# A change to a kernel

A Trainium2 kernel in raw Bass. Each change is traced through the code before it is run; then its result is given, and at the end why.

## The inputs

From the reference program:

~~~python
D_MODEL = 1024
BATCH = 1
SEQ = 256
DEPTH = 2
N_A = DEPTH // 2
N_B = DEPTH - N_A
N_META = 16
POOL_WINDOWS = (2, 4, 8, 16)
N_POOL_GROUPS = len(POOL_WINDOWS)
POOL_GROUP_DIM = D_MODEL // N_POOL_GROUPS
MAX_WINDOW = max(POOL_WINDOWS)
N_HEADS = 8
QK_NOPE_DIM = 128
QK_ROPE_DIM = 64
V_HEAD_DIM = 128
Q_LORA_RANK = 384
KV_LORA_RANK = 256
ROPE_THETA = 10000.0
ATTN_SCALE = (QK_NOPE_DIM + QK_ROPE_DIM) ** -0.5
Q_BLOCK = 128
N_EXPERT_GROUPS = 4
EXPERTS_PER_GROUP = 8
N_EXPERTS = N_EXPERT_GROUPS * EXPERTS_PER_GROUP
TOP_K_IN_GROUP = 2
D_EXPERT = 256
MOE_GROUP_ROWS = 256
RMS_EPS = 1e-6
NEG_INF = -1e30
D_FF = 2816
NORM_EPS = 1e-6
NSA_HEADS = 8
NSA_KV_HEADS = 2
NSA_GROUP = NSA_HEADS // NSA_KV_HEADS
NSA_HEAD_DIM = 64
CMP_BLOCK = 32
CMP_STRIDE = 16
SEL_BLOCK = 64
SEL_TOPK = 16
WINDOW = 512
FORCE_SCORE = 1e4
SSD_HEADS = 16
SSD_HEAD_DIM = 64
SSD_D_INNER = SSD_HEADS * SSD_HEAD_DIM
SSD_GROUPS = 2
SSD_STATE = 128
SSD_CONV = 4
SSD_CHUNK = 128
SSD_NORM_EPS = 1e-5
def setup_inputs(seed=0):
    out = dict(first_inputs(seed))
    for name, value in second_inputs(seed + 1).items():
        if name != "x":
            out[name + "_2"] = value
    return out
def setup_inputs(seed=0):
    import zlib
    import numpy as np
    out = dict(_drawn_inputs(seed))
    spreads = {}
    factors = {'b_q_norm': 3.362,
     'router_g_bias': 3.202,
     'a_cmp_pe_k_2': 191.128,
     'a_cmp_pe_v_2': 8.0,
     'c_w1_2': 8.0,
     'c_w2_2': 8.0,
     'c_ln_b_2': 5.739,
     'c_k_k_2': 7.438}
    for name, (base, spread) in spreads.items():
        noise = np.random.default_rng([zlib.crc32(name.encode()), seed]).standard_normal(out[name].shape)
        drawn = base * np.exp(spread * noise) if base else spread * noise
        out[name] = __import__('jax').numpy.asarray(drawn.astype(out[name].dtype))
    for name, factor in factors.items():
        out[name] = (out[name] * factor).astype(out[name].dtype)
    return out
~~~

## The kernel

This version passes the check below. Parts that the changes do not touch are left out, as marked.

~~~python
import math
from contextlib import ExitStack
import numpy as np
import concourse.bass as bass
from concourse import mybir
F32 = mybir.dt.float32
F32R = mybir.dt.float32r
ALU = mybir.AluOpType
ACT = mybir.ActivationFunctionType
AX = mybir.AxisListType.X
P = 128
D = 1024
KT = D // P
SEQ = 256
N_META = 16
L1 = SEQ + N_META
Q_TILES_1 = [(0, 128), (128, 128), (256, 16)]
NEG = -1e30
EPS = [1e-6, 1e-5, 64e-5, 4e-6]
# ... lines 20 to 30 left out
N_EXP = N_GROUPS * PER_GROUP
TURNS = N_EXP // 4
D_EXP = 256
# ... lines 34 to 38 left out
HD = 64
CMP_BLOCK = 32
# ... lines 41 to 58 left out
C_ID, C_ONE, C_CAUSAL, C_TRI, C_ROT, C_HEAD = 0, 128, 256, 384, 512, 640
# ... lines 60 to 112 left out
UNIT = 2048
# ... lines 114 to 147 left out
    gu = np.concatenate([g, u], axis=2)
# ... lines 149 to 153 left out
    gu = np.concatenate([g, u], axis=4)
    dn = np.asarray(down).reshape(TURNS, 4, D_EXP // P, P, 2, 512).transpose(0, 4, 2, 3, 1, 5)
# ... lines 156 to 164 left out
    first = [np.concatenate([i[f"a_cmp_w1_{kind}_2"][0].reshape(CMP_BLOCK, HD, HD).transpose(1, 0, 2).reshape(HD, -1)] * 2) for kind in "kv"]
# ... lines 166 to 226 left out
    for layer in range(2):
# ... lines 228 to 251 left out
        self.sem = nc.alloc_semaphore(name)
# ... lines 253 to 256 left out
    def at(self, n):
        return self.sem, self.base + n
    def one(self):
        self.given += 1
        return self.sem, 1
# ... lines 262 to 271 left out
        self.units, at = [], {}
# ... lines 273 to 286 left out
        self.slot, self.before, self.turn = [], [], []
# ... lines 288 to 302 left out
    def free(self, u, at):
        self.freed_by[u] = at
    def arrived(self, u):
        return self.loaded[self.slot[u]], 16 * self.turn[u]
    def buf(self, u):
        _, _, rows, n = self.units[u]
        if self.slot[u] < SLOTS:
            return self.W[0:rows, self.slot[u], 0:n]
        if self.slot[u] < SLOTS + EXTRA:
            return self.extra[0:rows, self.slot[u] - SLOTS, 0:n]
        return self.borrowed[self.slot[u] - SLOTS - EXTRA][0][0:rows, 0:n]
# ... lines 314 to 335 left out
        self.sq = nc.alloc_sbuf_tensor("sq", [P, KT, L1], F32)
        self.rs = nc.alloc_sbuf_tensor("rs", [P, 2, L1], F32)
# ... lines 338 to 340 left out
        self.ps = nc.alloc_psum_tensor("ps", [P, 8, 512], F32)
        self.small = nc.alloc_sbuf_tensor("small", [P, 8], F32)
        self.eps = nc.alloc_sbuf_tensor("eps", [P, len(EPS)], F32)
        self.dve_step, self.act_step = Signal(nc, "dve_step"), Signal(nc, "act_step")
    def sig(self, name):
        if name not in self.signals:
            self.signals[name] = self.spare.pop() if self.spare else Signal(self.nc, name)
        return self.signals[name].begin()
# ... lines 349 to 356 left out
    def con(self, at, n=P):
        return self.cst[:, at:at + n]
    def col(self, name, i=0, n=1):
        at = VEC_AT[name] + i
        return self.vec[:, at:at + n]
def link(eng, signal, instruction):
    instruction.then_inc(*signal.one())
    eng.wait_ge(*signal.now())
# ... lines 365 to 367 left out
        self.name, self.x, self.store, self.T, self.token_tiles, self.by, self.after, self.onto = name, x, store, T, tiles, by, after, onto
# ... lines 369 to 377 left out
        self.K, self.group = K, group
        self.loads = [(g, b) for g in group for b in range(len(g.loads))]
    def run(self, before, banks=8):
        K, nc, S = self.K, self.K.nc, self.K.stream
        made = K.sig("lin_made")
        stored = {"vector": K.sig("lin_stored_v"), "scalar": K.sig("lin_stored_s")}
        units = [S.take(g.name, b) for g, b in self.loads]
# ... lines 385 to 447 left out
def pool_mixer(K):
    nc, I, S = K.nc, K.ins, K.stream
    gt = KT // POOL_G
    band_unit, w_unit = S.take("pool_band"), S.take("pool_w")
    with ExitStack() as ctx:
# ... lines 453 to 465 left out
        eps_set, squared_a, squared_v, rooted, inverse = (K.sig(n) for n in ("eps_set", "squared", "squared_v", "rooted", "inverse"))
        scaled, mixed, stored_a, stored_v, made = (K.sig(n) for n in ("scaled", "mixed", "tile_stored_a", "tile_stored", "tile_made"))
# ... lines 468 to 513 left out
        def _(act):
            eps = K.eps[:, EPS.index(1e-6):EPS.index(1e-6) + 1]
# ... lines 516 to 553 left out
            def add(g):
                for m in range(g * gt, (g + 1) * gt):
                    dve.wait_ge(*made.at(m + 1))
                    nc.vector.scalar_tensor_tensor(out=K.h[:, m], in0=K.ps[:, m, 0:L1], scalar=K.col("a_scale", m),
                                                   in1=K.h[:, m], op0=ALU.mult, op1=ALU.add)
# ... lines 559 to 567 left out
def first_of(dve, K, mask, score, top):
    nc, n = K.nc, mask.shape[2]
    iota = K.con(C_IOTA + 8 - n, n).rearrange("p (a n) -> p a n", a=1).to_broadcast([P, 3, n])
    link(dve, K.dve_step, nc.vector.tensor_tensor(score, mask, iota, ALU.mult))
# ... lines 572 to 577 stand in the diff
        def sb(name, shape, dt=F32):
            return ctx.enter_context(nc.sbuf_tensor(f"{name}_{layer}", shape, dt))
        gate, pos = sb("gate", [P, 3, N_EXP]), sb("pos", [P, 3, N_EXP])
        count = sb("count", [1, 1], mybir.dt.int32)
        xh, xl, xr = sb("xh", [P, 2, D], F32R), sb("xl", [P, 2, D], F32R), sb("xr", [REST, D], F32R)
        small = sb("small", [P, 3, 64])
        S.extra = sb("w_extra", [P, EXTRA, UNIT])
        counted, placed, priced = K.sig("counted"), K.sig("pos_ready"), K.sig("gates_ready")
        x_taken, xl_made = K.sig("x_taken"), K.sig("xl_made")
        routing = route(K, layer, ctx, gain, small, gate, pos, count, (xh, xl, xr), counted, placed, priced, x_taken, xl_made)
        flat = lambda buf: buf[:].rearrange("p k t -> p (k t)")
        S.borrowed = [(flat(K.sq), routing["squares_read"])]
        gu_done, dn_done = K.sig("experts_gu_done"), K.sig("experts_dn_done")
        gu, dn = {}, {}
        for what, j in MOE_ORDER:
            u = S.take(f"moe_{what}_{layer}", j)
            if what == "gu":
                gu[j] = u
                S.free(u, gu_done.at(j + 1))
# ... lines 597 to 604 stand in the diff
            S.advance(sp)
        @block.tensor
        def _(pe):
# ... lines 608 to 614 stand in the diff
                in_slots["tensor"](pe)
        @block.scalar
        def _(act):
# ... lines 618 to 624 stand in the diff
                in_slots["scalar"](act)
        @block.vector
# ... lines 627 to 636 left out
        S.extra, S.borrowed = None, []
def route(K, layer, ctx, gain, small, gate, pos, count, x, counted, placed, priced, x_taken, xl_made):
    nc, S_ = K.nc, K.stream
    nr = N_GROUPS + N_EXP
    xh, xl, xr = x
# ... lines 642 to 645 left out
    bias = S_.buf(unit)[:, KT * 64:]
# ... lines 647 to 649 left out
    scaled, squared, summed, rooted = K.sig("scaled"), K.sig("squared"), K.sig("summed"), K.sig("rooted")
# ... lines 651 to 707 left out
        eps = EPS.index(1e-6)
# ... lines 709 to 723 left out
    def vector(dve, build_first):
# ... lines 725 to 727 left out
        S = lambda a, b: small[:, :, a:b]
# ... lines 729 to 765 left out
        def low(half):
# ... lines 767 to 790 left out
        do(v.tensor_tensor(S(24, 32), S(48, 56), S(62, 63).to_broadcast([P, 3, 8]), ALU.mult))
        do(v.tensor_tensor(S(32, 40), S(32, 40), S(24, 32), ALU.add))
# ... lines 793 to 799 stand in the diff
    def sb(name, shape, dt=F32):
        return ctx.enter_context(nc.sbuf_tensor(f"{name}_{layer}", shape, dt))
    sel, selr = sb("sel", [P, 2, 2, P], F32R), sb("sel_rest", [REST, 2, P], F32R)
    of_quad, gate_of = sb("slot_gates", [P, 4]), sb("slot_gate", [P, 2, 1])
    xg = sb("xg", [P, 2, KT, P])
    spread = sb("spread", [P, 2, L1], F32R)
    sil, hid = sb("slot_sil", [P, 2, D_EXP]), sb("slot_hid", [P, 2, D_EXP])
    hidT = sb("slot_hidT", [P, 2, ET, P])
    yt = sb("slot_y", [P, 2, D], F32R)
    s = lambda name: Signal(nc, f"slot_{name}_{layer}")
    sel_made, gate_ready, x_made, xg_a, xg_v = s("sel"), s("gated"), s("x_made"), s("xg_a"), s("xg_v")
    spread_made, spread_taken = s("spread"), s("spread_out")
# ... lines 812 to 839 stand in the diff
            for t, (t0, tn) in enumerate(Q_TILES_1):
                mm = nc.tensor.matmul(K.ps[:, 3, 288:292], onehot[t], gate[0:tn, t, 4 * i:4 * i + 4], start=t == 0, stop=t == 2)
            mm.then_inc(spread_made.sem, 1)
        def gate_up(i, ks):
            for k in ks:
                pe.wait_ge(*S.arrived(gu[KT * i + k]))
                w = S.buf(gu[KT * i + k])
                for j in range(4):
                    R = slice(j * CAP, (j + 1) * CAP)
                    mm = nc.tensor.matmul(K.ps[R, i % 2, :], xg[:, i % 2, k, R], w[:, j * 512:(j + 1) * 512],
                                          start=k == 0, stop=k == KT - 1, tile_position=(0, j * CAP))
# ... lines 851 to 857 stand in the diff
        def down(i):
# ... lines 859 to 872 left out
        def by_token(i, ms):
            pe.wait_ge(y_split.sem, 2 * i + 1 + ms[0] // 4)
            pe.wait_ge(spread_taken.sem, i + 1)
            for m in ms:
                if KT * i + m >= 2:
                    pe.wait_ge(added.sem, KT * i + m - 1)
# ... lines 879 to 923 stand in the diff
                nc.scalar.activation(sil[:, (i - 1) % 2], K.ps[:, (i - 1) % 2, 0:D_EXP], ACT.Silu).then_inc(silu_made.sem, 1)
                for half in range(2):
                    act.wait_ge(*dn_done.at(4 * i - 2 + 2 * half))
                    if i >= 2:
                        act.wait_ge(back.sem, KT * (i - 2) + 4 * half + 4)
# ... lines 929 to 940 stand in the diff
        column = lambda ap, tn: ap.rearrange("p (e a) -> p e a", a=1).to_broadcast([tn, 4, CAP])
        def choose(i):
            if i >= 2:
                dve.wait_ge(spread_made.sem, i - 1)
# ... lines 945 to 950 left out
            last.then_inc(sel_made.sem, 1)
        def price(i):
            dve.wait_ge(spread_taken.sem, i + 1)
            v.tensor_tensor(of_quad[:], of_quad[:], K.con(C_QUAD, 4), ALU.mult).then_inc(gate_ready.sem, 1)
            dve.wait_ge(gate_ready.sem, 2 * i + 1)
# ... lines 956 to 962 stand in the diff
            dve.wait_ge(y_taken.sem, 2 * i + 1 + half)
            v.tensor_tensor(yt[:, 1, at], K.ps[:, 4 + half], yt[:, 0, at], ALU.subtract).then_inc(y_split.sem, 1)
        if first:
# ... lines 966 to 972 stand in the diff
                dve.wait_ge(silu_made.sem, i)
                v.scalar_tensor_tensor(out=hid[:, (i - 1) % 2], in0=sil[:, (i - 1) % 2], scalar=gate_of[:, (i - 1) % 2],
                                       in1=K.ps[:, (i - 1) % 2, D_EXP:2 * D_EXP], op0=ALU.mult, op1=ALU.mult).then_inc(hid_made.sem, 1)
                dve.wait_ge(hid_turned.sem, i)
                v.tensor_copy(hidT[:, (i - 1) % 2], K.ps[:, 2, 0:ET * P].rearrange("p (m c) -> p m c", m=ET)).then_inc(hidT_made.sem, 1)
# ... lines 978 to 981 left out
            if i:
# ... lines 983 to 985 left out
                for m in range(KT):
                    if (i, m) == (TURNS, 4):
# ... lines 988 to 997 stand in the diff
        return ctx.enter_context(nc.sbuf_tensor(f"{name}_{layer}", shape, F32))
# ... lines 999 to 1001 left out
    hid, sil = [tiles[ET * j:ET * (j + 1)] for j in range(4)], tiles[4 * ET:5 * ET]
# ... lines 1003 to 1005 left out
    silu_made, gated = sg("silu_made"), sg("gated")
    gate_up_ready = lambda i, j: (gu_made.sem, 3 * i + j + 1) if j < 3 else gu_done.at(KT * (i + 1))
# ... lines 1008 to 1014 stand in the diff
            mm = nc.tensor.transpose(K.ps[0:N_EXP, 7, t0:t0 + tn], gate[0:tn, i], K.cst[0:tn, C_ID:C_ID + tn])
        mm.then_inc(turned.sem, 1)
        pe.wait_ge(copied.sem, 1)
        def gate_up(i, j):
# ... lines 1019 to 1034 left out
        for n, (i, half, j, m) in enumerate(downs):
# ... lines 1036 to 1041 left out
            for k in range(ET):
# ... lines 1043 to 1046 left out
                if n % 16 == 15:
                    mm.then_inc(dn_done.sem, 1)
            if n % 16 < 15:
                mm.then_inc(d_made.sem, 1)
    def scalar(act):
        for e in range(N_EXP):
            act.wait_ge(*gate_up_ready(*divmod(e, 4)))
# ... lines 1054 to 1060 stand in the diff
            last = nc.vector.tensor_tensor(K.xn[:, k], K.xn[:, k], K.ps[:, 6, 0:L1], ALU.mult)
        last.then_inc(copied.sem, 1)
        def hidden(e):
            dve.wait_ge(gate_spread.sem, e + 1)
            dve.wait_ge(*gate_up_ready(*divmod(e, 4)))
            for m in range(ET):
                dve.wait_ge(silu_made.sem, ET * e + m + 1)
                nc.vector.tensor_tensor(sil[m], sil[m], K.ps[:, 7, 0:L1], ALU.mult).then_inc(gated.sem, 1)
                dve.wait_ge(gated.sem, ET * e + m + 1)
                nc.vector.tensor_tensor(hid[e % 4][m], sil[m], K.ps[:, 2 + m, 0:L1], ALU.mult).then_inc(hid_made.sem, 1)
        for n, (i, half, j, m) in enumerate(downs):
# ... lines 1072 to 1106 left out
def project_heads(K, oT):
    nc, S = K.nc, K.stream
    parts, half_unit, n = 3, UNIT // 2, KT // 2
    with ExitStack() as ctx:
# ... lines 1111 to 1114 left out
        units = [S.take("b_w_o", u) for u in range(n)]
        x_high, x_split, w_high, w_split, made = K.sig("x_high"), K.sig("x_split"), K.sig("w_high"), K.sig("w_split"), K.sig("lin_made")
# ... lines 1117 to 1154 left out
            def remainder(u, j):
                dve.wait_ge(*w_high.at(2 * u + j + 1))
                nc.vector.tensor_tensor(wl[:, u % parts, halves[j]], S.buf(units[u])[:, halves[j]], wh[:, u % parts, halves[j]],
                                        ALU.subtract).then_inc(*w_split.one())
# ... lines 1159 to 1179 left out
    nc, S = K.nc, K.stream
    units = [("head", h) for h in range(4)] + [("tail", 0)] + [("head", h) for h in range(4, 8)] + [("tail", 1)]
# ... lines 1182 to 1197 left out
        rs = K.rs[:, 1]
# ... lines 1199 to 1201 left out
        hk_made, hq_made, sq_made, summed, rooted = K.sig("hk_made"), K.sig("hq_made"), K.sig("squared"), K.sig("summed"), K.sig("rooted")
# ... lines 1203 to 1227 left out
            def down(unit_pair, m, x, bank):
                u, at, wide = unit_pair[m // 2], m % 2 * P, (256, P)[m // 2]
                pe.wait_ge(*S.arrived(u))
                for k in range(KT):
                    if x is hk and m == 0:
                        pe.wait_ge(*hk_made.at(k + 1))
                    mm = nc.tensor.matmul(K.ps[:, bank, 0:L1], S.buf(u)[:, k * wide + at:k * wide + at + P], x[:, k], start=k == 0, stop=k == KT - 1)
                return mm
# ... lines 1236 to 1478 left out
    def __init__(self, K, gain, factor, rows_at=4):
        self.K, self.gain, self.grow, self.rows_at = K, gain, factor ** -2, rows_at
        K.posts += 1
        sig = lambda name: K.sig(f"post_{name}_{K.posts % 2}")
# ... lines 1483 to 1492 left out
        nc, K = self.K.nc, self.K
# ... lines 1494 to 1499 left out
    def scalar(self, act):
        nc, K = self.K.nc, self.K
        eps = EPS.index(self.grow * 1e-6)
        for t in range(2):
            act.wait_ge(*self.made.at(t + 1))
            link(act, K.act_step, nc.scalar.activation(self.junk[:, t].rearrange("p (b n) -> p b n", b=2), self.bank(t), ACT.Square, accum_out=self.ss[:, 0, t:t + 1]))
            nc.scalar.activation(self.ss[:, 1, t:t + 1], self.ss[:, 0, t:t + 1], ACT.Sqrt, bias=K.eps[:, eps:eps + 1],
                                 scale=self.grow / D).then_inc(*self.squared.one())
            act.wait_ge(*self.inverse.at(t + 1))
            nc.scalar.activation(self.y[:, t, 512:], self.bank(t)[:, 1], ACT.Copy, scale=self.ss[:, 2, t:t + 1]).then_inc(*self.scaled_a.one())
    def vector(self, dve):
        nc, K = self.K.nc, self.K
        for t in range(2):
            dve.wait_ge(*self.squared.at(t + 1))
            nc.vector.reciprocal(self.ss[:, 2, t:t + 1], self.ss[:, 1, t:t + 1]).then_inc(*self.inverse.one())
            dve.wait_ge(*self.inverse.at(t + 1))
            nc.vector.tensor_scalar(self.y[:, t, 0:512], self.bank(t)[:, 0], self.ss[:, 2, t:t + 1], None, ALU.mult).then_inc(*self.scaled_v.one())
    def update(self, dve, k):
        nc, K = self.K.nc, self.K
# ... lines 1519 to 1523 left out
        self.K, self.post, self.free_at = K, post, post.rows_at
# ... lines 1525 to 1528 left out
    def tensor(self, pe):
        self.post.turn(pe, 1)
    def scalar(self, act):
        pass
# ... lines 1533 to 1538 left out
    def vector(self, dve, k):
        self.post.update(dve, k)
class AfterExperts:
    def __init__(self, K):
        self.K, self.free_at = K, 0
        self.squared_a, self.squared_v, self.summed = K.sig("norm_squared"), K.sig("norm_squared_v"), K.sig("norm_summed")
        self.rooted, self.inverse, self.made = K.sig("norm_rooted"), K.sig("norm_inverse"), K.sig("x_made")
# ... lines 1546 to 1550 left out
    def tensor(self, pe):
        K, nc = self.K, self.K.nc
        for k in range(KT):
            pe.wait_ge(*(self.squared_a, self.squared_v)[k % 2].at(k // 2 + 1))
            mm = nc.tensor.matmul(K.ps[:, 7, 0:L1], K.con(C_ONE), K.sq[:, k], start=k == 0, stop=k == KT - 1)
        mm.then_inc(*self.summed.one())
    def scalar(self, act):
        K, nc = self.K, self.K.nc
        for k in range(0, KT, 2):
            nc.scalar.activation(K.sq[:, k], K.h[:, k], ACT.Square).then_inc(*self.squared_a.one())
        act.wait_ge(*self.summed.at(1))
        nc.scalar.activation(K.rs[:, 0], K.ps[:, 7, 0:L1], ACT.Sqrt, bias=K.eps[:, 0:1], scale=1.0 / D).then_inc(*self.rooted.one())
    def gpsimd(self, pool):
        K, nc = self.K, self.K.nc
# ... lines 1565 to 1570 left out
        K, nc = self.K, self.K.nc
# ... lines 1572 to 1575 left out
    def vector(self, dve, k):
        K, nc = self.K, self.K.nc
        nc.vector.scalar_tensor_tensor(out=K.xn[:, k, 0:SEQ], in0=K.h[:, k, N_META:], scalar=K.col("final_norm", k), in1=K.rs[:, 1, N_META:],
                                       op0=ALU.mult, op1=ALU.mult).then_inc(*self.made.one())
class NormAfterPost:
    def __init__(self, K, post, gain, X):
        self.K, self.post, self.gain, self.X = K, post, gain, X
        self.squared, self.summed, self.rooted = K.sig("norm_squared"), K.sig("norm_summed"), K.sig("norm_rooted")
        self.inverse, self.made = K.sig("norm_inverse"), K.sig("x_made")
    def total(self):
        return self.K.ps[:, self.post.rows_at, 0:SEQ]
    def tensor(self, pe):
        K, nc = self.K, self.K.nc
        self.post.turn(pe, 1)
        for k in range(KT):
            pe.wait_ge(*self.squared.at(k + 1))
            mm = nc.tensor.matmul(self.total(), K.con(C_ONE), self.X[:, k], start=k == 0, stop=k == KT - 1)
        mm.then_inc(*self.summed.one())
    def scalar(self, act):
        K, nc = self.K, self.K.nc
        for k in range(KT):
            act.wait_ge(*self.post.updated.at(k + 1))
            nc.scalar.activation(self.X[:, k], K.h[:, k, 0:SEQ], ACT.Square).then_inc(*self.squared.one())
        act.wait_ge(*self.summed.at(1))
        nc.scalar.activation(K.rs[:, 0, 0:SEQ], self.total(), ACT.Sqrt, bias=K.eps[:, 0:1], scale=1.0 / D).then_inc(*self.rooted.one())
    def root(self, dve):
        K, nc = self.K, self.K.nc
# ... lines 1603 to 1608 left out
        K, nc = self.K, self.K.nc
        nc.vector.scalar_tensor_tensor(out=self.X[:, k], in0=K.h[:, k, 0:SEQ], scalar=self.gain[:, k:k + 1], in1=K.rs[:, 1, 0:SEQ],
                                       op0=ALU.mult, op1=ALU.mult).then_inc(*self.made.one())
    def vector(self, dve):
        self.root(dve)
        for k in range(KT):
            self.make(dve, k)
def ffn(K, name, g_in, g_out, entry):
    nc, S = K.nc, K.stream
    n_down = FF_T // 2
    parts = 4
    half_unit = UNIT // 2
    gate_at, down_at = entry.free_at, 4 - entry.free_at
    with ExitStack() as ctx:
        def sb(label, shape, dt=F32):
            return ctx.enter_context(nc.sbuf_tensor(f"{label}_{K.next()}", shape, dt))
        high, low = sb("ffn_wh", [P, parts, UNIT], F32R), sb("ffn_wl", [P, parts, UNIT], F32R)
# ... lines 1626 to 1628 left out
        part_low, z = sb("ffn_part_low", [P, 2, SEQ]), sb("ffn_z", [P, 2, 2, SEQ])
        sil, hid = sb("ffn_sil", [P, 2, SEQ]), sb("ffn_hid", [P, 2, SEQ])
        sq = K.sq[:, :, 0:SEQ]
# ... lines 1632 to 1647 stand in the diff
        @block.sync
        def _(sp):
            S.advance(sp)
        @block.tensor
        def _(pe):
            tile = lambda a, k: slice((a * KT + k) * P, (a * KT + k + 1) * P)
            def by_high(b, s, a, k):
                return nc.tensor.matmul(pair_of(b)[:, a], high[:, s, tile(a, k)], X[:, k], start=k == 0, stop=False)
# ... lines 1656 to 1681 stand in the diff
                    first, final = u == 0 and k == 0, u == n_down - 1 and k == 1
                    tok = slice(t * P, (t + 1) * P)
                    for half in range(2):
                        w = slice(k * D + half * 512, k * D + (half + 1) * 512)
                        out = K.ps[:, down_at + 2 * t + half, :]
                        nc.tensor.matmul(out, hidh[:, f, tok], high[:, s, w], start=first, stop=False)
                        nc.tensor.matmul(out, hidh[:, f, tok], low[:, s, w], start=False, stop=False)
# ... lines 1689 to 1702 stand in the diff
                if n < last - 1:
                    for t in range(2):
                        mm = down(i, n % parts, t)
                    mm.then_inc(*unit_done.one())
                    continue
# ... lines 1708 to 1714 stand in the diff
            post.turn(pe, 0)
        @block.scalar
        def _(act):
            def round_unit(n, part=None):
                act.wait_ge(*S.arrived(units[n]))
                if n >= parts:
                    act.wait_ge(*unit_done.at(n - parts + 1))
                at = slice(0, UNIT) if part is None else slice(part * half_unit, (part + 1) * half_unit)
                nc.scalar.copy(high[:, n % parts, at], S.buf(units[n])[:, at]).then_inc(*w_high.one())
            def round_tokens(k):
                act.wait_ge(*entry.ready(k))
                nc.scalar.activation(XH[:, k], entry.src(k), ACT.Copy, scale=g_in[:, k:k + 1]).then_inc(*x_high.one())
# ... lines 1727 to 1731 left out
                    round_unit(k // 3, (1, 0, 1)[k // 2])
            for j in range(2):
# ... lines 1734 to 1762 stand in the diff
                    pool.wait_ge(*summed.at(j))
                nc.gpsimd.tensor_tensor(sq[:, 0:w], sq[:, 0:w], sq[:, w:2 * w], ALU.add).then_inc(*summed.one())
            entry.gpsimd(pool)
        @block.vector
        def _(dve):
            def split_tokens(k):
                dve.wait_ge(*x_high.at(k + 1))
# ... lines 1770 to 1784 stand in the diff
                if b >= 8:
                    dve.wait_ge(*unit_done.at(order["dn", (b - 8) // 2] + 1))
                dve.wait_ge(*silu_made.at(b + 1))
                nc.vector.tensor_tensor(hid[:, b % 2], sil[:, b % 2], z[:, b % 2, 1], ALU.mult).then_inc(*product.one())
                dve.wait_ge(*product.at(b + 1))
                nc.vector.tensor_copy(hidh[:, b % 8], hid[:, b % 2]).then_inc(*hid_high.one())
                dve.wait_ge(*hid_high.at(b + 1))
                nc.vector.tensor_tensor(hidl[:, b % 8], hid[:, b % 2], hidh[:, b % 8], ALU.subtract).then_inc(*hid_made.one())
                dve.wait_ge(*hid_made.at(b + 1))
            entry.vector_first(dve)
            entry.vector(dve, 0)
            for k in range(KT):
# ... lines 1797 to 1808 stand in the diff
            post.vector(dve)
    return post
TT = [(0, P), (P, P)]
def nsa_ssd(K, post, gain, post_gain):
# ... lines 1813 to 1816 left out
    with ExitStack() as outer:
        joined = outer.enter_context(nc.sbuf_tensor("joined", [P, 2, 512 + SSD_INNER], F32))
        with ExitStack() as ctx:
# ... lines 1820 to 1825 left out
            with ExitStack() as inner:
                qkv = inner.enter_context(nc.sbuf_tensor("qkv", [P, 8, SEQ], F32))
                xbc = inner.enter_context(nc.sbuf_tensor("xbc", [P, XBC // P, SEQ], F32))
# ... lines 1829 to 1842 left out
def branches(K, X, qkv, tv, xbc, z, cv, rows, dta, acs, joined):
    nc, S = K.nc, K.stream
    scale = HD ** -0.5
    NT = XBC // P
# ... lines 1847 to 1850 left out
    half = CMP_STRIDE
    units = [(b, v, g) for b in range(2) for v in range(NSA_KV) for g in range(NSA_GROUP)]
# ... lines 1853 to 1870 left out
        misc, first = S.take("cmp_misc"), [S.take("cmp_w1", j) for j in range(2)]
# ... lines 1872 to 2160 left out
    nc, S = K.nc, K.stream
# ... lines 2162 to 2168 left out
        w_high, w_split, row_done = K.sig("w_high"), K.sig("w_split"), K.sig("unit_done")
        units = [S.take(name, u) for u in range(n // 2)]
# ... lines 2171 to 2185 left out
            def add(f, t, half):
                out, tok, w = K.ps[:, 4 + 2 * t + half, :], slice(t * P, (t + 1) * P), slice(half * 512, (half + 1) * 512)
                s = f % parts
                nc.tensor.matmul(out, fh[:, f, tok], wh[:, s, w], start=f == 0, stop=False)
                nc.tensor.matmul(out, fl[:, f, tok], wh[:, s, w], start=False, stop=False)
                return nc.tensor.matmul(out, fh[:, f, tok], wl[:, s, w], start=False, stop=f == n - 1)
# ... lines 2192 to 2225 left out
            def remainder(f):
                dve.wait_ge(*w_high.at(f + 1))
                nc.vector.tensor_tensor(wl[:, f % parts], rows(f), wh[:, f % parts], ALU.subtract).then_inc(*w_split.one())
# ... lines 2229 to 2244 left out
    units = [(c, g, q) for c in range(2) for g in range(SSD_GROUPS) for q in range(2)]
# ... lines 2246 to 2261 left out
        xd_made, gated, rooted = K.sig("x_ready"), K.sig("gated"), K.sig("rooted")
# ... lines 2263 to 2465 left out
def rwkv_factors(K, norm, r, k, sg, a, kk, ar, cl, low, mix_v, mix_r):
    nc, S = K.nc, K.stream
# ... lines 2468 to 2472 left out
    with ExitStack() as ctx:
        inv = ctx.enter_context(nc.sbuf_tensor("rw_inv", [P, 2, 2 * KT], F32))
        mixed = ctx.enter_context(nc.sbuf_tensor("rw_mix", [P, 3, KT, SEQ], F32))
# ... lines 2476 to 2478 left out
        raised, summed, rooted = K.sig("squared"), K.sig("summed"), K.sig("rooted")
        edge, shifted = K.sig("edge"), K.sig("shifted")
        inv_in, spread, cum, cexp = K.sig("inv_in"), K.sig("tile_made"), K.sig("exp_asked"), K.sig("exp_done")
        first, second = S.take("c_wa1"), S.take("c_wa2")
# ... lines 2483 to 2670 left out
    nc, S = K.nc, K.stream
# ... lines 2672 to 2810 left out
        S, Sd = (room2[:, j * KT * HD:(j + 1) * KT * HD].rearrange("p (f i) -> p f i", i=HD) for j in range(2))
# ... lines 2812 to 2891 left out
    nc, S = K.nc, K.stream
# ... lines 2893 to 2897 left out
        sq_in, sq_done, scaled = K.sig("exp_asked"), K.sig("exp_done"), K.sig("gated")
# ... lines 2899 to 2964 left out
    for layer in range(2):
# ... lines 2966 to 2972 left out
    K = Core(nc, ins)
# ... lines 2974 to 3000 left out
~~~

## The check

Each version is built for the chip and then run in the instruction-level simulator with its race detector on. The run must end, and the outputs must be finite and agree with the reference within bounds. A version can fail by a data race, a semaphore race, a deadlock, NaN or inf, wrong values, a read of memory that it has not written, or a refusal by the build. The simulator fills memory that was never written with NaN and refuses most reads of bytes that still belong to an earlier tile.

## Change 1, to the kernel above

~~~diff
--- before.py
+++ after.py
@@ -572,6 +572,7 @@
     link(dve, K.dve_step, nc.vector.reduce_max(top, score, AX))
     link(dve, K.dve_step, nc.vector.tensor_tensor(mask, score, top.to_broadcast([P, 3, n]), ALU.is_equal))
 REST = 32 + N_META
+QUARTER_BANKS = (2, 6, 3, 7)
 def moe(K, layer, gain):
     nc, S = K.nc, K.stream
     with ExitStack() as ctx:
@@ -597,8 +598,8 @@
             else:
                 dn[j] = u
                 S.free(u, dn_done.at(j + 1))
-        in_slots = experts_in_slots(K, layer, ctx, gate, pos, (xh, xl, xr), placed, x_taken, xl_made, gu, dn, gu_done, dn_done)
-        over_all = experts_over_all(K, layer, ctx, small, in_slots["room"], in_slots["first_taken"], gate, priced, gu, dn, gu_done, dn_done)
+        in_slots = experts_in_slots(K, layer, ctx, gate, pos, (xh, xl, xr), priced, x_taken, xl_made, gu, dn, gu_done, dn_done)
+        over_all = experts_over_all(K, layer, ctx, small, in_slots["room"], gate, priced, gu, dn, gu_done, dn_done)
         block = ctx.enter_context(nc.Block())
         @block.sync
         def _(sp):
@@ -608,7 +609,6 @@
             routing["tensor"](pe)
             pe.wait_ge(*counted.at(1))
             fullest = K.fullest(pe, count)
-            in_slots["tensor_first"](pe)
             with pe.If(fullest > CAP):
                 over_all["tensor"](pe)
             with pe.Else():
@@ -618,7 +618,6 @@
             routing["scalar"](act)
             act.wait_ge(*counted.at(1))
             fullest = K.fullest(act, count)
-            in_slots["scalar_first"](act)
             with act.If(fullest > CAP):
                 over_all["scalar"](act)
             with act.Else():
@@ -793,7 +792,7 @@
         v.tensor_tensor(groups(gate[:]), in_group(32), of_group, ALU.mult).then_inc(*priced.one())
         dve.wait_ge(*priced.now())
     return {"tensor": tensor, "scalar": scalar, "vector": vector, "squares_read": summed.at(1)}
-def experts_in_slots(K, layer, ctx, gate, pos, x, placed, x_taken, xl_made, gu, dn, gu_done, dn_done):
+def experts_in_slots(K, layer, ctx, gate, pos, x, priced, x_taken, xl_made, gu, dn, gu_done, dn_done):
     nc, S = K.nc, K.stream
     ET = D_EXP // P
     xh, xl, xr = x
@@ -812,28 +811,38 @@
     y_split = s("y_split")
     silu_made, hid_made, hid_turned, hidT_made = s("silu"), s("hid"), s("turn"), s("hidT")
     y_taken, back, added = s("y_out"), s("back"), s("added")
-    def tensor(pe, first=False):
+    def tensor(pe):
         def gather(i, halves):
             pe.wait_ge(sel_made.sem, i + 1)
             for half in halves:
-                if i == 0:
-                    pe.wait_ge(*x_taken.at(half + 1))
-                    pe.wait_ge(*xl_made.at(half + 1))
                 if half == 0 and i >= 2:
                     pe.wait_ge(hidT_made.sem, i - 1)
-                if half == 1 and i >= 1:
-                    pe.wait_ge(xg_v.sem, i)
                 if half == 1 and i >= 2:
-                    pe.wait_ge(spread_taken.sem, i - 1)
+                    pe.wait_ge(xg_v.sem, i - 1)
+                if half == 1:
+                    pe.wait_ge(spread_taken.sem, i)
                 for k in range(4):
-                    f, to = (4 * half + k) * P, K.ps[:, 2 + half, k * P:(k + 1) * P]
-                    for t in range(2):
-                        nc.tensor.matmul(to, xh[:, t, f:f + P], sel[:, i % 2, t], start=t == 0, stop=False)
-                        nc.tensor.matmul(to, xl[:, t, f:f + P], sel[:, i % 2, t], start=False, stop=False)
-                    mm = nc.tensor.matmul(to, xr[:, f:f + P], selr[:, i % 2], start=False, stop=True)
+                    mm = gather_slice(i, 4 * half + k, K.ps[:, 2 + half, k * P:(k + 1) * P])
                 mm.then_inc(x_made.sem, 1)
+        def gather_slice(i, k, to):
+            f = k * P
+            for t in range(2):
+                nc.tensor.matmul(to, xh[:, t, f:f + P], sel[:, i % 2, t], start=t == 0, stop=False)
+                nc.tensor.matmul(to, xl[:, t, f:f + P], sel[:, i % 2, t], start=False, stop=False)
+            return nc.tensor.matmul(to, xr[:, f:f + P], selr[:, i % 2], start=False, stop=True)
+        def gather_first(q):
+            pe.wait_ge(sel_made.sem, 1)
+            pe.wait_ge(*x_taken.at(q // 2 + 1))
+            pe.wait_ge(*xl_made.at(q // 2 + 1))
+            for k in range(2):
+                mm = gather_slice(0, 2 * q + k, K.ps[:, QUARTER_BANKS[q], k * P:(k + 1) * P])
+            mm.then_inc(x_made.sem, 1)
         def turn_gates(i):
-            pe.wait_ge(xg_v.sem, min(i + 2, TURNS))
+            if i:
+                pe.wait_ge(xg_v.sem, min(i + 1, TURNS - 1))
+            else:
+                pe.wait_ge(*priced.at(1))
+                pe.wait_ge(xg_a.sem, 3)
             onehot = [(sel[:, i % 2, t] if t < 2 else selr[0:N_META, i % 2]).bitcast(F32) for t in range(3)]
             for t, (t0, tn) in enumerate(Q_TILES_1):
                 nc.tensor.transpose(K.ps[:, 3, t0:t0 + tn], onehot[t], K.cst[0:tn, C_ID:C_ID + tn])
@@ -851,7 +860,7 @@
                 mm.then_inc(gu_done.sem, 1)
         def turn_hidden(i):
             pe.wait_ge(hid_made.sem, i + 1)
-            pe.wait_ge(xg_a.sem, min(i + 2, TURNS))
+            pe.wait_ge(xg_a.sem, 4 + min(i + 1, TURNS - 1))
             for m in range(ET):
                 mm = nc.tensor.transpose(K.ps[:, 2, m * P:(m + 1) * P], hid[:, i % 2, m * P:(m + 1) * P], K.con(C_ID))
             mm.then_inc(hid_turned.sem, 1)
@@ -879,45 +888,55 @@
                 to, f = K.ps[:, 6 + m % 2, 0:L1], slice(m * P, (m + 1) * P)
                 nc.tensor.matmul(to, yt[:, 0, f], spread[:, i % 2], start=True, stop=False)
                 nc.tensor.matmul(to, yt[:, 1, f], spread[:, i % 2], start=False, stop=True).then_inc(back.sem, 1)
-        if first:
-            gather(0, (0,))
-            return
-        for i in range(TURNS):
-            pe.wait_ge(xg_a.sem, i + 1)
-            if i:
-                pe.wait_ge(xg_v.sem, i + 1)
+        gather_first(0)
+        for q in range(4):
+            if q < 3:
+                gather_first(q + 1)
+            else:
+                turn_gates(0)
+            pe.wait_ge(xg_a.sem, q + 1)
+            gate_up(0, (2 * q, 2 * q + 1))
+        gather(1, (0, 1))
+        turn_hidden(0)
+        for i in range(1, TURNS):
+            pe.wait_ge(xg_a.sem, 4 + i)
+            pe.wait_ge(xg_v.sem, i)
             gate_up(i, (0, 1))
-            if i:
+            if i > 1:
                 turn_hidden(i - 1)
             gate_up(i, (2, 3))
-            if i:
-                down(i - 1)
-            else:
-                gather(0, (1,))
-            if i + 1 < TURNS:
-                gather(i + 1, (0,))
-            if i == 0:
-                pe.wait_ge(xg_v.sem, 1)
+            down(i - 1)
+            if i == TURNS - 1:
+                turn_gates(i)
+                by_token(i - 1, range(0, 4))
+                by_token(i - 1, range(4, KT))
+                gate_up(i, (4, 5, 6, 7))
+                continue
+            gather(i + 1, (0,))
             gate_up(i, (4, 5))
-            if i + 1 < TURNS:
-                gather(i + 1, (1,))
+            gather(i + 1, (1,))
             gate_up(i, (6,))
             turn_gates(i)
-            if i:
-                by_token(i - 1, range(0, 4))
+            by_token(i - 1, range(0, 4))
             gate_up(i, (7,))
-            if i:
-                by_token(i - 1, range(4, KT))
+            by_token(i - 1, range(4, KT))
         turn_hidden(TURNS - 1)
         down(TURNS - 1)
         by_token(TURNS - 1, range(4, KT))
-    def scalar(act, first=False):
+    def scalar(act):
         def take_x(i):
-            act.wait_ge(x_made.sem, 2 * i + 1)
+            act.wait_ge(x_made.sem, 2 * i + 3)
             nc.scalar.copy(xg[:, i % 2, 0:4], K.ps[:, 2].rearrange("p (k s) -> p k s", k=4)).then_inc(xg_a.sem, 1)
-        if first:
-            take_x(0)
-            return
+        def take_spread(i):
+            act.wait_ge(spread_made.sem, i + 1)
+            if i >= 2:
+                act.wait_ge(gate_ready.sem, 2 * i)
+            nc.scalar.copy(of_quad[:], K.ps[:, 3, 288:292])
+            nc.scalar.copy(spread[:, i % 2], K.ps[:, 3, 0:L1]).then_inc(spread_taken.sem, 1)
+        for q in range(4):
+            act.wait_ge(x_made.sem, q + 1)
+            nc.scalar.copy(xg[:, 0, 2 * q:2 * q + 2], K.ps[:, QUARTER_BANKS[q], 0:2 * P].rearrange("p (k s) -> p k s", k=2)).then_inc(xg_a.sem, 1)
+        take_spread(0)
         for i in range(TURNS + 1):
             if i:
                 act.wait_ge(*gu_done.at(KT * i))
@@ -929,12 +948,8 @@
                     nc.scalar.copy(yt[:, 0, half * 512:(half + 1) * 512], K.ps[:, 4 + half]).then_inc(y_taken.sem, 1)
             if i + 1 < TURNS:
                 take_x(i + 1)
-            if i < TURNS:
-                act.wait_ge(spread_made.sem, i + 1)
-                if i >= 2:
-                    act.wait_ge(gate_ready.sem, 2 * i)
-                nc.scalar.copy(of_quad[:], K.ps[:, 3, 288:292])
-                nc.scalar.copy(spread[:, i % 2], K.ps[:, 3, 0:L1]).then_inc(spread_taken.sem, 1)
+            if 0 < i < TURNS:
+                take_spread(i)
     def vector(dve, first=0):
         v = nc.vector
         slots = lambda ap: ap.rearrange("p (e c) -> p e c", c=CAP)
@@ -956,7 +971,7 @@
             v.reduce_sum(gate_of[:, i % 2], of_quad[:], AX).then_inc(gate_ready.sem, 1)
             dve.wait_ge(gate_ready.sem, 2 * i + 2)
         def take_x(i):
-            dve.wait_ge(x_made.sem, 2 * i + 2)
+            dve.wait_ge(x_made.sem, 2 * i + 4)
             v.tensor_copy(xg[:, i % 2, 4:8], K.ps[:, 3].rearrange("p (k s) -> p k s", k=4)).then_inc(xg_v.sem, 1)
         def split_y(i, half):
             at = slice(half * 512, (half + 1) * 512)
@@ -966,7 +981,6 @@
             choose(0)
             return
         choose(1)
-        take_x(0)
         for i in range(TURNS + 1):
             if i:
                 price(i - 1)
@@ -988,10 +1002,9 @@
                         split_y(i - 1, 1)
                     dve.wait_ge(back.sem, KT * (i - 1) + m + 1)
                     v.tensor_tensor(K.h[:, m], K.h[:, m], K.ps[:, 6 + m % 2, 0:L1], ALU.add).then_inc(added.sem, 1)
-    return {"tensor": tensor, "scalar": scalar, "vector": vector, "tensor_first": lambda pe: tensor(pe, True),
-            "scalar_first": lambda act: scalar(act, True), "vector_first": lambda dve, i: vector(dve, 1),
-            "room": (xg, sil, hid, hidT), "first_taken": xg_a}
-def experts_over_all(K, layer, ctx, small, room, first_taken, gate, priced, gu, dn, gu_done, dn_done):
+    return {"tensor": tensor, "scalar": scalar, "vector": vector, "vector_first": lambda dve, i: vector(dve, 1),
+            "room": (xg, sil, hid, hidT)}
+def experts_over_all(K, layer, ctx, small, room, gate, priced, gu, dn, gu_done, dn_done):
     nc, S = K.nc, K.stream
     ET = D_EXP // P
     def sb(name, shape):
@@ -1008,7 +1021,6 @@
     downs = [(i, half, j, m) for i in range(TURNS) for half in range(2) for j in range(4) for m in range(4)]
     def tensor(pe):
         pe.wait_ge(*priced.at(1))
-        pe.wait_ge(first_taken.sem, 1)
         for i, (t0, tn) in enumerate(Q_TILES_1):
             nc.tensor.matmul(K.ps[:, 6, t0:t0 + tn], small[0:tn, i, 21:22].to_broadcast([tn, P]), K.cst[0:tn, C_ID:C_ID + tn], start=True, stop=True)
         for i, (t0, tn) in enumerate(Q_TILES_1):
@@ -1054,7 +1066,6 @@
             for m in range(ET):
                 nc.scalar.activation(sil[m], K.ps[:, m, 0:L1], ACT.Silu).then_inc(silu_made.sem, 1)
     def vector(dve):
-        dve.wait_ge(first_taken.sem, 1)
         dve.wait_ge(turned.sem, 1)
         nc.vector.tensor_copy(gT[:], K.ps[0:N_EXP, 7, 0:L1])
         for k in range(KT):
@@ -1632,16 +1643,15 @@
         rs = K.rs[:, 1, 0:SEQ]
         x_high, x_split, squared, summed = K.sig("x_high"), K.sig("x_split"), K.sig("squared"), K.sig("squares_added")
         totalled, rooted = K.sig("summed"), K.sig("rooted")
-        w_high, w_split, first_split, unit_done = K.sig("w_high"), K.sig("w_split"), K.sig("first_split"), K.sig("unit_done")
+        w_high, w_split, unit_done = K.sig("w_high"), K.sig("w_split"), K.sig("unit_done")
         low_copied, added, scaled, silu_made, product, hid_high, hid_made = (
             K.sig(s) for s in ("low_copied", "halves_added", "pair_scaled", "silu_made", "product", "hid_high", "hid_made"))
         post = PostNorm(K, g_out, 0.5, down_at)
         order = {what: n for n, what in enumerate(FF_ORDER)}
         last = len(FF_ORDER) - 1
         units = [S.take(f"{name}_{what}", i) for what, i in FF_ORDER]
-        S.free(units[0], first_split.at(2))
-        for n, u in enumerate(units[1:], 1):
-            S.free(u, w_split.at(n))
+        for n, u in enumerate(units):
+            S.free(u, w_split.at(n + 1))
         pair_of = lambda b: K.ps[:, gate_at + 2 * (b % 2):gate_at + 2 * (b % 2) + 2]
         total = K.ps[:, down_at + 3, 0:SEQ]
         block = ctx.enter_context(nc.Block())
@@ -1656,26 +1666,31 @@
             def by_low(b, s, a, k):
                 return nc.tensor.matmul(pair_of(b)[:, a, 0:SEQ], low[:, s, tile(a, k)], XH[:, k], start=False, stop=k == KT - 1)
             def gate_up_first():
-                for k0 in range(0, KT, 4):
+                for b in range(2):
+                    for k0 in range(0, KT, 4):
+                        for a in range(2):
+                            pe.wait_ge(*w_high.at(2 * b + a + 1))
+                            for k in range(k0, k0 + 4):
+                                if b == 0:
+                                    pe.wait_ge(*x_split.at(k + 1))
+                                by_high(b, b, a, k)
+                for b in range(2):
+                    pe.wait_ge(*w_split.at(b + 1))
                     for a in range(2):
-                        pe.wait_ge(*w_high.at(a + 1))
-                        for k in range(k0, k0 + 4):
-                            pe.wait_ge(*x_split.at(k + 1))
-                            by_high(0, 0, a, k)
-                for a in range(2):
-                    pe.wait_ge(*first_split.at(a + 1))
-                    for k in range(KT):
-                        mm = by_low(0, 0, a, k)
-                return mm
+                        for k in range(KT):
+                            mm = by_low(b, b, a, k)
+                    mm.then_inc(*unit_done.one())
             def gate_up(b, n):
-                if b >= 2:
-                    pe.wait_ge(*added.at(b - 1))
-                pe.wait_ge(*w_split.at(n))
+                pe.wait_ge(*added.at(b - 1))
+                pe.wait_ge(*w_split.at(n + 1))
                 for a in range(2):
                     for k in range(KT):
                         by_high(b, n % parts, a, k)
                         mm = by_low(b, n % parts, a, k)
-                return mm
+                    if n == 2 and a == 0:
+                        pe.wait_ge(*summed.at(3))
+                        nc.tensor.matmul(total, K.con(C_ONE), sq[:, 0], start=True, stop=True).then_inc(*totalled.one())
+                mm.then_inc(*unit_done.one())
             def down(u, s, t):
                 for k in range(2):
                     f = (2 * u + k) % 8
@@ -1689,14 +1704,14 @@
                         mm = nc.tensor.matmul(out, hidl[:, f, tok], high[:, s, w], start=False, stop=final)
                 return mm
             entry.tensor(pe)
+            gate_up_first()
             for n, (what, i) in enumerate(FF_ORDER[0:last]):
+                if n < 2:
+                    continue
                 if what == "gu":
-                    (gate_up(i, n) if n else gate_up_first()).then_inc(*unit_done.one())
-                    if n == 1:
-                        pe.wait_ge(*summed.at(3))
-                        nc.tensor.matmul(total, K.con(C_ONE), sq[:, 0], start=True, stop=True).then_inc(*totalled.one())
+                    gate_up(i, n)
                     continue
-                pe.wait_ge(*w_split.at(n))
+                pe.wait_ge(*w_split.at(n + 1))
                 pe.wait_ge(*hid_made.at(2 * i + 2))
                 if i == 0:
                     pe.wait_ge(*rooted.at(1))
@@ -1708,7 +1723,7 @@
                 for t in range(2):
                     down(i, n % parts, t)
                     if t == 0:
-                        pe.wait_ge(*w_split.at(last))
+                        pe.wait_ge(*w_split.at(last + 1))
                         pe.wait_ge(*hid_made.at(2 * i + 4))
                     down(i + 1, last % parts, t).then_inc(*post.made.one())
             pe.wait_ge(*added.at(FF_T))
@@ -1734,29 +1749,36 @@
                 for k in range(4 * j, 4 * j + 4):
                     last_square = nc.scalar.activation(sq[:, k], entry.src(k), ACT.Square)
                 last_square.then_inc(*squared.one())
+            def copy_low(b):
+                act.wait_ge(*unit_done.at(order["gu", b] + 1))
+                if b:
+                    act.wait_ge(*added.at(b))
+                nc.scalar.copy(part_low[:], pair_of(b)[:, :, SEQ:]).then_inc(*low_copied.one())
+            def silu(b):
+                act.wait_ge(*scaled.at(b + 1))
+                nc.scalar.activation(sil[:, b % 2], z[:, b % 2, 0], ACT.Silu).then_inc(*silu_made.one())
             round_unit(2)
+            copy_low(0)
+            round_unit(3)
+            copy_low(1)
+            round_unit(4)
+            act.wait_ge(*totalled.at(1))
+            nc.scalar.activation(K.rs[:, 0, 0:SEQ], total, ACT.Sqrt, bias=K.eps[:, 0:1], scale=1.0 / D).then_inc(*rooted.one())
+            silu(0)
+            silu(1)
             for n, (what, i) in enumerate(FF_ORDER):
+                if n < 2:
+                    continue
                 if what == "gu":
-                    act.wait_ge(*unit_done.at(n + 1))
-                    if i:
-                        act.wait_ge(*added.at(i))
-                    nc.scalar.copy(part_low[:], pair_of(i)[:, :, SEQ:]).then_inc(*low_copied.one())
+                    copy_low(i)
                 if n + 3 <= last:
                     round_unit(n + 3)
                 if what == "gu":
-                    if i == 0:
-                        act.wait_ge(*totalled.at(1))
-                        nc.scalar.activation(K.rs[:, 0, 0:SEQ], total, ACT.Sqrt, bias=K.eps[:, 0:1], scale=1.0 / D).then_inc(*rooted.one())
-                    act.wait_ge(*scaled.at(i + 1))
-                    nc.scalar.activation(sil[:, i % 2], z[:, i % 2, 0], ACT.Silu).then_inc(*silu_made.one())
+                    silu(i)
             entry.settled(act)
             post.scalar(act)
         @block.gpsimd
         def _(pool):
-            for part in range(2):
-                pool.wait_ge(*w_high.at(part + 1))
-                at = slice(part * half_unit, (part + 1) * half_unit)
-                nc.gpsimd.tensor_tensor(low[:, 0, at], S.buf(units[0])[:, at], high[:, 0, at], ALU.subtract).then_inc(*first_split.one())
             pool.wait_ge(*squared.at(2))
             for j, w in enumerate((4, 2, 1)):
                 if j:
@@ -1770,15 +1792,13 @@
                 nc.vector.scalar_tensor_tensor(out=XL[:, k], in0=entry.src(k), scalar=g_in[:, k:k + 1], in1=XH[:, k],
                                                op0=ALU.mult, op1=ALU.subtract).then_inc(*x_split.one())
             def remainder(n):
-                dve.wait_ge(*w_high.at(n + 3))
+                dve.wait_ge(*w_high.at(n + 3 if n else 2))
                 s = n % parts
                 nc.vector.tensor_tensor(low[:, s], S.buf(units[n]), high[:, s], ALU.subtract).then_inc(*w_split.one())
-            def scale(b):
+            def add(b):
                 dve.wait_ge(*low_copied.at(b + 1))
                 nc.vector.tensor_tensor(z[:, b % 2], pair_of(b)[:, :, 0:SEQ], part_low[:], ALU.add).then_inc(*added.one())
-                if b == 0:
-                    dve.wait_ge(*rooted.at(1))
-                    link(dve, K.dve_step, nc.vector.reciprocal(rs, K.rs[:, 0, 0:SEQ]))
+            def scale(b):
                 dve.wait_ge(*added.at(b + 1))
                 nc.vector.tensor_tensor(z[:, b % 2], z[:, b % 2], K.rs[:, 1:2, 0:SEQ].to_broadcast([P, 2, SEQ]), ALU.mult).then_inc(*scaled.one())
             def times(b):
@@ -1797,12 +1817,26 @@
                 if k + 1 < KT:
                     entry.vector(dve, k + 1)
                 split_tokens(k)
+            remainder(0)
             remainder(1)
             remainder(2)
+            add(0)
+            remainder(3)
+            add(1)
+            dve.wait_ge(*rooted.at(1))
+            link(dve, K.dve_step, nc.vector.reciprocal(rs, K.rs[:, 0, 0:SEQ]))
+            scale(0)
+            scale(1)
+            remainder(4)
+            times(0)
+            times(1)
             for n, (what, i) in enumerate(FF_ORDER):
+                if n < 2:
+                    continue
                 if what == "gu":
+                    add(i)
                     scale(i)
-                if 1 <= n <= last - 2:
+                if 3 <= n <= last - 2:
                     remainder(n + 2)
                 if what == "gu":
                     times(i)
~~~

### Trace

1. The diff, in order.
 - Module: `QUARTER_BANKS = (2, 6, 3, 7)`.
 - `moe`: `priced` passed to `experts_in_slots` in place of `placed`; `first_taken`, `tensor_first` and `scalar_first` go.
 - Slot tensor code: `gather` loses its i == 0 waits and gets new thresholds on `xg_v` and `spread_taken`; `gather_slice` and `gather_first` are new (banks 2, 6, 3, 7, `sel_made`, `x_taken`, `xl_made`, `x_made`); `turn_gates` and `turn_hidden` get new thresholds (banks 3, 2).
 - Slot tensor loop: turn 0 peeled in quarters, last turn handled apart.
 - Slot scalar: four quarter copies to `xg[:, 0]`, `take_spread` split out, `take_x` at `2 * i + 3`.
 - Slot vector: `take_x` at `2 * i + 4`, `take_x(0)` gone.
 - `over_all`: two `first_taken` waits gone.
 - `ffn`: `first_split` removed, `w_split` shifted by one, first two units handled together, scale split into `add` and `scale`, pool's remainder moved to vector.

2. Counts of `x_made`. `gather_first` is called for q = 0 to 3 and increments once each, giving 4. `gather(1, (0, 1))` gives 5 and 6, `gather(2, ...)` gives 7 and 8. Scalar `take_x(i)` waits 2i+3: 5 for i = 1, 7 for i = 2. Vector waits 2i+4: 6, 8. Each names the right half.

3. Counts of `xg_a` and `xg_v`. Four quarter copies, then one per turn: turn i is in at 4+i, and `pe.wait_ge(xg_a.sem, 4 + i)` matches. Vector's first `take_x` is now turn 1, so turn i is in at `xg_v` = i, as `gate_up(i)` waits. `turn_hidden(0)` waits xg_a 4+1 = 5, so bank 2, filled by `gather(1, (0, ...))`, is read before it is overwritten. `turn_gates(1)` waits `xg_v` 2, the copy of bank 3 filled by `gather(2, (1,))`.

4. Turn 0 banks. Does `turn_gates(0)` overwrite quarter 2 in bank 3 too soon? It waits `xg_a` 3, and scalar copies quarters in order, so that copy is complete. It reads `gate` after `priced.at(1)`. Quarters 1 and 3 in banks 6 and 7 are read before `by_token(0)` writes there, since `gate_up(0, (6, 7))` waits `xg_a` 4. What the router last did in banks 6 and 7 is in lines left out.

5. Bank 3 afterwards. `gather` now has:
 `if half == 1: pe.wait_ge(spread_taken.sem, i)`
 The former line was `pe.wait_ge(spread_taken.sem, i - 1)` for i >= 2. For i = 1 the wait is 1. `turn_gates(0)` has already been issued at q = 3, its last matmul does `mm.then_inc(spread_made.sem, 1)`, and scalar's `take_spread(0)` waits 1 and increments `spread_taken` to 1. Scalar reaches that after its fourth quarter copy, which needs only `gather_first(3)`, issued before. So `gather(1, (0, 1))` goes through.

6. Loop trip i = 1. TURNS is `N_EXP // 4`; with the reference's 32 experts that is 8, so i = 1 is not the last turn. Tensor order: `gate_up(1, (0, 1))`, `gate_up(1, (2, 3))`, `down(0)`, `gather(2, (0,))`, `gate_up(1, (4, 5))`, `gather(2, (1,))`, `gate_up(1, (6,))`, `turn_gates(1)`.
 `gather(2, (0,))` waits `hidT_made` 1, which the hidden work of turn 0 supplies. `gather(2, (1,))` waits `xg_v` 1 and `spread_taken` 2.
 Who brings `spread_taken` to 2? Scalar's `take_spread(1)`, in its trip i = 1, which begins `act.wait_ge(spread_made.sem, 2)`. `spread_made` is incremented once per `turn_gates`, and `turn_gates(1)` stands after `gather(2, (1,))` in the same tensor stream.

7. Is there another increment that could supply the 2? The printed increments of `spread_taken` are only the one in `take_spread`. Its other readers agree with one per turn: `by_token` and `price` wait `i + 1` for turn i. `take_spread(0)` has run once, outside the loop, and the loop's call is guarded by `0 < i`. So the value is 1 while tensor waits for 2. A semaphore wait in the tensor stream holds what follows it: the Trainium skill's TensorE page says only LDWEIGHTS is pulled ahead and matmuls stay in program order, so `turn_gates(1)` cannot pass the wait.

8. The other engines at that point. Scalar finishes `take_x(2)` (x_made 7 comes from `gather(2, (0,))`) and stops at `spread_made` 2. Vector needs `x_made` 8 for turn 2 and `spread_taken` 2 for `price(1)`, both behind the stopped tensor stream. This is a closed cycle: tensor waits for scalar, scalar for tensor.

9. Is the branch taken? It is the `Else` of `fullest > CAP`. With CAP 32 (four experts' slots fill 128 columns), the counts depend on the inputs; an even routing of 272 tokens, two each over 32 experts, averages 17. If both layers overflowed, only `over_all` would run. The slot path is the one laid out for the usual case, but the counts cannot be formed here.

10. `of_quad` reuse: does `take_spread(1)` race with `price(0)`? `gate_ready` is waited only from i = 2. In trip 1 scalar first waits `dn_done.at(2)`, which needs `down(0)`, hence hidden 0, which reads `gate_of` after `price(0)`. Ordered.

11. `over_all` without `first_taken`: the earlier gather in bank 2 before the branch is gone too, so the waits had nothing left to protect.

12. `ffn`, briefly. `remainder(0)` waits `w_high` 2, `remainder(1)` 4, `remainder(2)` 5, consistent with four half-roundings for units 0 and 1. `w_split` n+1 now means unit n, matching `S.free(u, w_split.at(n + 1))` and the tensor waits. Units 0 and 1 use the two different bank pairs, and `by_low` adds with `start=False` in the bank opened by `by_high`. Vector does `remainder(2)` before `add(0)`, so `gate_up(2)` gets `w_split` 3; scalar's `copy_low(1)` waits `added` 1 before reusing `part_low`. `round_unit(4)` waits `unit_done` 1, given by the first unit. The sum of squares needs `FF_ORDER[2]` to be a "gu"; that list is left out. No cycle appears in the printed lines.

13. Weighing. The one fault found is `spread_taken.sem, i` in `gather`, one too high from i = 2 on, waiting on work issued later in the same stream. On the slot path it is certain on every schedule, in the first trip of the loop. The unseen router lines for banks 6 and 7 and the branch choice are the remaining doubt. The forecast is that the run stops in a deadlock.

Verdict before the run: it deadlocks (chance of passing: 4 in 100).

### Result

The version deadlocked.

~~~text
DeadlockException: Deadlock detected!
simulate(): machine quiescent with 55 timeline(s) still parked — deadlock:
  core 0 I-265: parked on SemWait { wait: SyncWait { sync_type: semaphore, id: 142, ant_name: Some("experts_gu_done"), wait_mode: sem_ge_imm, wait_value: Some(15), wait_reg: None }, receive_overhead_ns: 0 }
  core 0 I-3358: parked on SemWait { wait: SyncWait { sync_type: semaphore, id: 150, ant_name: Some("slot_spread_out_0"), wait_mode: sem_ge_imm, wait_value: Some(2), wait_reg: None }, receive_overhead_ns: 29 }
~~~

## Trying a fix

Steps 6 and 7 found this fault. `I-3358` is parked on `slot_spread_out_0` at 2, the `spread_taken` wait of `gather(2, (1,))`. The `experts_gu_done` wait for 15 likely needs `gate_up(1, (6,))`, behind it. Turn 1 needs count 1; later turns need `i - 1`.

~~~diff
--- before.py
+++ after.py
@@ -821,5 +821,5 @@
                     pe.wait_ge(xg_v.sem, i - 1)
                 if half == 1:
-                    pe.wait_ge(spread_taken.sem, i)
+                    pe.wait_ge(spread_taken.sem, max(i - 1, 1))
                 for k in range(4):
                     mm = gather_slice(i, 4 * half + k, K.ps[:, 2 + half, k * P:(k + 1) * P])
~~~

`gather(1, ...)` still waits for the copy after `turn_gates(0)`. From turn 2 on, `gather(i, (1,))` waits for the copy of `turn_gates(i - 2)`, the last earlier user of bank 3 besides x, and that is already issued. The increment not counted comes after the wait. The remaining risks are the router's left-out uses of banks 6 and 7 before `gather_first`, and the reordered `ffn`, which the deadlock hid. The printed counts agree, so a pass is likelier. Chance of passing: 82 in 100.

The patched version passed the check.

The pass confirms that the stop at `spread_taken` was the fault, and that the order of banks 6 and 7 and the reordered `ffn`, which the forecast left open, hold in the check; the patched version was not run on a chip. The patch cures the fault: each turn asks for the copy of the last spread put in bank 3, no more. The change keeps its early quarters.

## Why change 1 failed

The rule comes from the code: an in-order tensor stream must not wait for a count that later work in that stream has to supply. Before the change, `gather` waited for `i - 1` from i = 2 on, the count for the spread two turns back, and turn 1 needed no such wait, because `turn_gates(0)` came after its gather.

A chip would hang too (not run): the cycle lies in the program's own semaphores, and the Trainium skill's TensorE page keeps matmuls in program order.

The trace in hindsight. The forecast was right. Steps 5 to 7 decided it, and they hold. Step 9 could not tell which branch the inputs take; the parked wait on `slot_spread_out_0` shows that the slot path was entered in layer 0. Steps 4 and 12 left open the router's last use of banks 6 and 7 and the list `FF_ORDER`, both on left-out lines. The patched version keeps those parts unchanged and passed, so the simulator found no fault there; that settles nothing about a chip.

To carry over. When a change moves a wait's threshold in a software-pipelined loop, put the first steady trip's calls in stream order and check that any work of the same stream on which the awaited count depends, directly or through another engine, comes before the wait. Here the needed count was that of the last spread written to the bank, two turns back from i = 2 on.
